# A change to a kernel

A Trainium2 kernel in raw Bass. Each change is traced through the code before it is run; then its result is given, and at the end why.

## The inputs

From the reference program:

~~~python
D_MODEL = 1024
BATCH = 1
SEQ = 512
DEPTH = 1
HEAD_DIM = 64
ROPE_DIMS = HEAD_DIM // 4
ROPE_THETA = 500000.0
NORM_EPS = 1e-6
NEG_INF = -1e30
NSA_HEADS = 8
NSA_KV_GROUPS = 2
NSA_Q_PER_KV = NSA_HEADS // NSA_KV_GROUPS
CMP_BLOCK = 32
CMP_STRIDE = 16
CMP_HIDDEN = 256
SLC_BLOCK = 64
SLC_TOPN = 16
FORCE_SCORE = 1e3
WIN = 512
NSA_QBLOCK = 64
DIL_PATTERNS = ((128, 1), (512, 4), (2048, 16))
DIL_GROUPS = len(DIL_PATTERNS)
DIL_HEADS_PER_GROUP = 4
DIL_WIDTH = DIL_HEADS_PER_GROUP * HEAD_DIM
DIL_BLOCK = 128
NSA_Q_COLS = NSA_HEADS * HEAD_DIM
NSA_KV_COLS = NSA_KV_GROUPS * HEAD_DIM
NSA_GATE_COLS = 3 * NSA_HEADS
DIL_COLS = DIL_GROUPS * 3 * DIL_WIDTH
MERGE_COLS = 2 * D_MODEL
IN_COLS = NSA_Q_COLS + 6 * NSA_KV_COLS + NSA_GATE_COLS + DIL_COLS + MERGE_COLS
PEER_HEADS = 8
PEER_NKEYS = 128
PEER_TOPK = 16
PEER_QDIM = 128
PEER_N_EXPERTS = PEER_NKEYS ** 2
PEER_CHUNK = 128
DEPTH_2 = 2
POOL_WIDTH = 512
POOL_WINDOWS = (2, 4, 8, 16)
GLA_HEADS = 4
GLA_DK = 64
def setup_inputs(seed=0):
    out = dict(first_inputs(seed))
    for name, value in second_inputs(seed + 1).items():
        if name != "x":
            out[name + "_2"] = value
    return out
def setup_inputs(seed=0):
    import zlib
    import numpy as np
    out = dict(_drawn_inputs(seed))
    spreads = {}
    factors = {'nsa_q_norm': 3.524,
     'nsa_k_norm': 4.257,
     'dil_q_norm': 3.908,
     'dil_k_norm': 4.141,
     'norm_post_ffn_2': 3.421,
     'pool_scale_2': 9.674,
     'gla_norm_2': 15.795,
     'mla_q_norm_2': 8.0,
     'mla_kv_norm_2': 8.0}
    for name, (base, spread) in spreads.items():
        noise = np.random.default_rng([zlib.crc32(name.encode()), seed]).standard_normal(out[name].shape)
        drawn = base * np.exp(spread * noise) if base else spread * noise
        out[name] = __import__('jax').numpy.asarray(drawn.astype(out[name].dtype))
    for name, factor in factors.items():
        out[name] = (out[name] * factor).astype(out[name].dtype)
    return out
~~~

## The kernel

This version passes the check below. Parts that the changes do not touch are left out, as marked.

~~~python
from contextlib import ExitStack, contextmanager
import numpy as np
import concourse.bass as bass
from concourse import mybir
F32 = mybir.dt.float32
F32R = mybir.dt.float32r
I32 = mybir.dt.int32
BF16 = mybir.dt.bfloat16
U32 = mybir.dt.uint32
ACT = mybir.ActivationFunctionType
ALU = mybir.AluOpType
AX_X = mybir.AxisListType.X
P = 128
# ... lines 14 to 21 left out
N_CMP, CMP_ROWS = 31, 32
# ... lines 23 to 98 left out
def attention(nc, name, C, units, scale, cols, banks, beside):
    n_t = max(len(u.values) for u in units)
    n_p = max(len(u.parts) for u in units)
    scores_at, turned, mixed = banks
    places, L = len(scores_at), len(mixed)
    with Stage(nc, name) as st:
# ... lines 105 to 114 left out
        N = len(units)
        with nc.Block() as block:
# ... lines 117 to 120 left out
            def _(pe):
                def score(n):
# ... lines 123 to 125 left out
                    for col, w, q, keys, mcol, mw, mask in units[n].scores:
# ... lines 127 to 130 left out
                        mm = nc.tensor.matmul(out, C.mask_ident, mask, start=False, stop=True)
# ... lines 132 to 140 left out
                for n in range(N + 1):
                    if n < N:
# ... lines 143 to 147 left out
                        for j, (col, _) in enumerate(units[n].values):
                            mm = nc.tensor.transpose(turned[:, j * P:(j + 1) * P], probs[n % 2][:, col:col + P],
# ... lines 150 to 162 left out
            def _(dve):
# ... lines 164 to 196 left out
                def copy(n):
# ... lines 198 to 201 left out
                    nc.vector.tensor_copy(probs_t[n % 2][:, 0:h * P], turned[:, 0:h * P]).then_inc(copied_v, 1)
# ... lines 203 to 212 left out
            def _(act):
# ... lines 214 to 229 left out
                for n, u in enumerate(units):
# ... lines 231 to 234 left out
                    if k > h:
# ... lines 236 to 238 left out
                        nc.scalar.activation(probs_t[n % 2][:, h * P:k * P], turned[:, h * P:k * P],
# ... lines 240 to 247 left out
def paired_attention(nc, name, C, pairs, scale, cols, ps, beside, by_scalar):
    N, SIDES, WIDE, RING = len(pairs), 2, 4 * P, 3
    K, extra = len(pairs[0].parts), int(pairs[0].extra is not None)
    chunks = [extra + -(-len(p.values) // 2) for p in pairs]
    before = [sum(chunks[:n]) for n in range(N + 1)]
    scores = ps[:, 0:2048].rearrange("p (u c) -> p u c", u=SIDES)
    mixed, turned = ps[:, 2048:2048 + P], [ps[:, at] for at in (slice(2560, 3072), slice(3072, 3584))]
    with Stage(nc, name) as st:
# ... lines 256 to 274 left out
        with nc.Block() as block:
# ... lines 276 to 282 left out
            def _(pe):
                def score(n):
                    if n >= 1:
                        pe.wait_ge(exp_done, SIDES * n)
                    for bank, q, keys, width in pairs[n].products:
                        for u in range(SIDES):
                            nc.tensor.matmul(scores[:, u, bank:bank + width], q[u], keys[u], start=True, stop=False)
                        for after, at, mask in pairs[n].masks:
                            if after == bank:
                                for u in range(SIDES):
                                    mm = nc.tensor.matmul(scores[:, u, at:at + mask.shape[1]], C.mask_ident, mask, start=False, stop=True)
                    mm.then_inc(scored, 1)
                def turn(n, c):
                    g = before[n] + c
                    if g >= 2:
                        pe.wait_ge(*copied_after(g - 2))
                    if c < extra:
                        of = pairs[n].extra[0]
                        mm = nc.tensor.transpose(turned[g % 2][0:of.shape[1], 0:P], of, C.ident[:, :])
                    else:
                        blocks = blocks_of(n, c)
                        for u in range(SIDES):
                            for j, (col, _) in enumerate(blocks):
                                at = (u * len(blocks) + j) * P
                                mm = nc.tensor.transpose(turned[g % 2][:, at:at + P], probs[n % 2][:, u, col:col + P], C.ident[:, :])
                    mm.then_inc(turn_done, 1)
                def mix(n, c):
                    g = before[n] + c
                    pe.wait_ge(*copied_after(g))
                    if c == 0 and n >= 1:
                        pe.wait_ge(stored, n)
                    if c < extra:
                        v = pairs[n].extra[1]
                        mm = nc.tensor.matmul(mixed, v, probs_t[g % RING][0:v.shape[0], 0:P], start=True, stop=False)
                    else:
                        blocks = blocks_of(n, c)
                        for j, (_, v) in enumerate(blocks):
                            for u in range(SIDES):
                                rows, at = slice(64 * u, 64 * u + 64), (u * len(blocks) + j) * P
                                mm = nc.tensor.matmul(mixed[rows, :], v[:, rows], probs_t[g % RING][:, at:at + P],
# ... lines 323 to 328 stand in the diff
                    beside.tensor(pe, n)
                    for c in range(chunks[n]):
                        if c == extra:
                            pe.wait_ge(scaled, SIDES * (n + 1))
                        turn(n, c)
                        if c >= 1:
                            mix(n, c - 1)
                    mix(n, chunks[n] - 1)
            @block.vector
            def _(dve):
                V = nc.vector
                steps = Steps(dve, dve_steps)
                def largest(n):
                    dve.wait_ge(scored, n + 1)
                    if n >= 2:
                        dve.wait_ge(exp_done, SIDES * (n - 1))
                    width = pairs[n].parts[0][1]
                    for u in range(SIDES):
                        of = scores[:, u, :].rearrange("p (k c) -> p k c", k=K)[:, :, 0:width]
                        steps.after(V.tensor_reduce(top[n % 2][:, u, :], of, AX_X, ALU.max, negate=True))
                        V.tensor_scalar(bias[n % 2][:, u, :], top[n % 2][:, u, :], scale, None, ALU.mult).then_inc(max_done, 1)
                def weigh(n):
                    if n >= 2:
                        dve.wait_ge(scaled, SIDES * (n - 1))
                    for u in range(SIDES):
                        at = SIDES * n + u + 1
                        dve.wait_ge(exp_done, at)
                        V.reciprocal(rden[n % 2][:, u, :], den[n % 2][:, u, :]).then_inc(inverted, 1)
                        dve.wait_ge(inverted, at)
                        if weighted:
                            V.tensor_tensor(wgt[n % 2][:, u, :], rden[n % 2][:, u, :], pairs[n].weights[:, u, :],
                                            ALU.mult).then_inc(weights_done, 1)
                            dve.wait_ge(weights_done, at)
                        by = (wgt if weighted else rden)[n % 2]
                        for k, (col, width) in enumerate(pairs[n].parts):
                            pr = probs[n % 2][:, u, col:col + width]
                            ins = V.tensor_scalar(pr, pr, by[:, u, k:k + 1], None, ALU.mult)
                        ins.then_inc(scaled, 1)
                def copy(n, c):
                    g = before[n] + c
                    dve.wait_ge(turn_done, g + 1)
# ... lines 370 to 372 left out
                    V.tensor_copy(probs_t[g % RING][0:rows, 0:width], turned[g % 2][0:rows, 0:width]).then_inc(copied_v, 1)
# ... lines 374 to 383 left out
            def _(act):
# ... lines 385 to 394 left out
                def copy(n, c):
# ... lines 396 to 400 left out
                    S.activation(probs_t[g % RING][0:rows, 0:width], turned[g % 2][0:rows, 0:width], ACT.Copy).then_inc(copied_s, 1)
# ... lines 402 to 414 left out
class CompressedWeights:
# ... lines 416 to 418 left out
        self.gates, self.scale, self.bank, self.to = gates, scale, bank, to
# ... lines 420 to 430 left out
    def tensor(self, pe, n):
# ... lines 432 to 436 left out
        for j in range(2):
            for t in range(TT):
# ... lines 439 to 441 left out
                add = self.masks[:, t * N_CMP:(t + 1) * N_CMP].unsqueeze(1).to_broadcast([P, 2, N_CMP])
                mm = self.nc.tensor.matmul(out, self.ident, add, start=False, stop=True)
        mm.then_inc(self.scored, 1)
    def vector(self, dve, n):
# ... lines 446 to 449 left out
        if n in (1, 5):
            steps = Steps(dve, self.c_steps)
            steps.at(3 * h)
            of = self.bank[:, 0:16 * N_CMP].rearrange("p (j c) -> p j c", c=N_CMP)
# ... lines 454 to 456 left out
            steps.after(V.tensor_reduce(self.top[:, :], of, AX_X, ALU.max))
            V.tensor_tensor(self.shifted[:, :, :], of, self.top[:, :].unsqueeze(2).to_broadcast(wide), ALU.subtract).then_inc(self.shift_done, 1)
# ... lines 459 to 464 left out
        if n in (3, 7):
# ... lines 466 to 472 left out
            V.tensor_tensor(to, self.kept[:, :, :], self.wgt[:, :].unsqueeze(2).to_broadcast(wide), ALU.mult).then_inc(self.weighed, 1)
    def scalar(self, act, n):
        if n in (1, 5):
            act.wait_ge(self.shift_done, n // 4 + 1)
            of = self.shifted[:, :, :]
            self.nc.scalar.activation(of, of, ACT.Exp, scale=self.scale).then_inc(self.exp_done, 1)
    def gpsimd(self, pool):
        for h in range(self.HALVES):
# ... lines 481 to 483 left out
            for j in range(2):
                of, to = (x[:, 8 * j:8 * j + 8, :].rearrange("p (t u) c -> p t u c", u=2) for x in (self.shifted, self.kept))
                keep = self.keep.rearrange("p (t c) -> p t c", t=TT).unsqueeze(2).to_broadcast([P, TT, 2, N_CMP])
                self.nc.gpsimd.tensor_tensor(to, of, keep, ALU.mult).then_inc(self.keep_done, 1)
# ... lines 488 to 597 left out
        n, V, to, weight = self.SLOTS + j, self.nc.vector, self.sums[j % 2][:, :], self.dots[:, j:j + 1]
# ... lines 599 to 612 left out
def expert_choice(nc, name, C, q, subkeys, chosen, chunks, hidden, direct, ps, ps_t):
# ... lines 614 to 617 left out
    with Stage(nc, name) as st:
# ... lines 619 to 637 left out
        with nc.Block() as block:
# ... lines 639 to 701 left out
            def _(dve):
# ... lines 703 to 728 left out
                def sums(first, last, width):
# ... lines 730 to 732 left out
                    steps.mark(V.tensor_tensor(to, best[:, 0:HEADS, first:last].unsqueeze(3).to_broadcast(shape),
                                               best[:, HEADS:H2, 0:width].unsqueeze(2).to_broadcast(shape), ALU.add))
# ... lines 735 to 748 left out
                def tile(t):
# ... lines 750 to 759 left out
                    V.tensor_tensor(found_of(t, 2), top[:, :, :], top[:, :, 0:1].to_broadcast([P, HEADS, TOPK]),
# ... lines 761 to 763 left out
                    for side in range(2):
                        steps.after(V.tensor_tensor(
                            eq, C.iota[:, 0:TOPK].unsqueeze(1).unsqueeze(1).to_broadcast(wide),
                            bits_f[:, side, :, :].unsqueeze(3).to_broadcast(wide), ALU.is_equal))
                        pace.spend(2.3)
                        steps.after(V.tensor_tensor(
                            picked[:, :, :, :], eq,
                            at_f[:, side * HEADS:(side + 1) * HEADS, :].unsqueeze(2).to_broadcast(wide), ALU.mult))
# ... lines 772 to 781 left out
                    ins = V.tensor_tensor(to, found_of(t, 2), total[:, :].unsqueeze(2).to_broadcast([P, HEADS, TOPK]), ALU.mult)
# ... lines 783 to 819 left out
def expert_tables_and_outputs(nc, name, x, C, C2, chosen, w_dram, chunks, hidden, direct, ps, built, weighing, positions, constants):
    QUAD, TABLES, BUILT = 4, 3, 2
    N, PLACES = DENSE // QUAD, 6
# ... lines 823 to 828 left out
    with Stage(nc, name) as st:
# ... lines 830 to 839 left out
        a_hi_done, a_lo_done, turned = st.sem("a_hi_done"), st.sem("a_lo_done"), st.sem("turned")
# ... lines 841 to 861 left out
        with nc.Block() as block:
# ... lines 863 to 910 left out
            def _(dve):
# ... lines 912 to 967 left out
                dve.wait_ge(turned, 1)
# ... lines 969 to 971 left out
            def _(pe):
# ... lines 973 to 1001 left out
                mm.then_inc(turned, 1)
# ... lines 1003 to 1027 left out
class Angles:
    def __init__(self, nc, st, C, positions, constants):
        self.nc, self.C, self.positions, self.rows = nc, C, positions, slice(MLA_ROPE0, MLA_QK)
# ... lines 1031 to 1036 left out
    def load(self, sp):
        n = MLA_QK - MLA_ROPE0
        for to, of in self.constants:
            sp.dma_start(to, of).then_inc(self.constants_in, 16)
        sp.dma_start(self.pos_i[self.rows, :], self.positions.partition_broadcast(n)).then_inc(self.pos_in, 16)
    def begin(self, dve):
        V, rows, C = self.nc.vector, self.rows, self.C
# ... lines 1044 to 1062 left out
        steps.after(V.scalar_tensor_tensor(out=left, in0=turns, scalar=-c1, in1=angle, op0=ALU.mult, op1=ALU.add))
# ... lines 1064 to 1069 left out
        to = (self.C.sin2, self.C.cos2)[j]
# ... lines 1071 to 1075 left out
        self.bank, self.m, self.gate_dram, self.stored, self.taken = bank, m, gate_dram, stored, taken
# ... lines 1077 to 1140 left out
def pool_and_gla(nc, name, C, y, values, w_a2, w_pool, scale, m, head_root, bank, gates):
# ... lines 1142 to 1147 left out
    with Stage(nc, name) as st:
# ... lines 1149 to 1168 left out
        with nc.Block() as block:
# ... lines 1170 to 1314 left out
            def _(dve):
# ... lines 1316 to 1357 left out
                for t in range(TT):
                    dve.wait_ge(att_mm, t + 1)
                    for odd in range(2):
                        got = ps_c[odd][:, 256 * (t % 2):256 * (t % 2) + 256]
                        V.tensor_tensor(att[:, t, odd:4:2, :], got.rearrange("p (h t) -> p h t", h=2),
                                        C.same[:, :].unsqueeze(1).to_broadcast([P, 2, P]), ALU.mult).then_inc(att_done, 1)
# ... lines 1364 to 1379 left out
def latent_products(nc, name, C, gains, y, head_rstd, m, v, q, k, bank, stream, at, gates):
    rows, all_rows, nope = slice(MLA_ROPE0, MLA_QK), slice(0, MLA_QK), slice(0, MLA_ROPE0)
    N = MLA_HEADS + 1
# ... lines 1383 to 1386 left out
    with Stage(nc, name) as st:
# ... lines 1388 to 1395 left out
        with nc.Block() as block:
# ... lines 1397 to 1407 left out
            def _(pe):
# ... lines 1409 to 1446 left out
                for h in range(4):
                    if h >= 2:
                        pe.wait_ge(normed, h - 1)
                    nc.tensor.matmul(pair[h % 2], C.ident[:, 32 * h:32 * h + 1].to_broadcast([P, P]), head_rstd, start=True,
# ... lines 1451 to 1569 left out
    return sum(w for _, w in layout)
# ... lines 1571 to 1626 left out
def lay_chunks(w, cols=None):
    if cols is not None:
        w = np.concatenate([w, np.zeros((w.shape[0], 1), w.dtype)], 1)[:, cols]
    K, N = w.shape
# ... lines 1631 to 1633 left out
def layout(x):
# ... lines 1635 to 1692 left out
    a["l_up"] = all_of(lambda n: np.stack([lay_chunks(x[of][n]).reshape(DC // 2, 2, P, 4 * P) for of in ("w_a_2", "w_b_2", "w_c_2")],
                                          1).transpose(0, 1, 3, 2, 4).reshape(BRANCHES * DC // 2, P, D))
    for to, of in (("l_wo", "w_o_2"), ("l_down", "w_ffn_down_2")):
        a[to] = all_of(lambda n, of=of: lay_chunks(x[of][n]))
# ... lines 1697 to 1711 left out
def project_first(nc, name, A, C, consts, x, gains, h_hi, h_lo, x_rstd, z, gate_rows, head_rstd, tok, stream, bank):
    BANKS = 4
    with Stage(nc, name) as st:
        zsq = [st.sb(f"zsq{j}", [P, SEQ]) for j in range(2)]
        x_in = [st.sem(f"x_in{k}") for k in range(DC)]
        res = Residual(nc, st, C, x, gains["norm1"], h_hi, h_lo, x_rstd, z[:, 10:18, :], None, False, x_in)
# ... lines 1718 to 1722 left out
        with nc.Block() as block:
# ... lines 1724 to 1748 left out
            def _(pe):
# ... lines 1750 to 1756 left out
                res.first_two(pe, stream, 0, bank, total)
                for n in range(2, N_FIRST):
                    if n == 5:
                        pe.wait_ge(res.rstd_done, 1)
# ... lines 1761 to 1772 left out
            def _(act):
# ... lines 1774 to 1779 left out
                for k in range(DC):
                    res.high(act, k)
# ... lines 1782 to 1784 left out
                res.root(act, total)
# ... lines 1786 to 1800 left out
            def _(dve):
# ... lines 1802 to 1808 left out
                for k in range(DC):
                    res.low(dve, k)
                    if k in (0, 2, 4):
                        stream.low(dve, k // 2)
                res.invert(dve)
# ... lines 1814 to 1821 left out
def rope_and_compress(nc, name, A, C, gains, h_hi, h_lo, z, gate_rows, head_rstd, tok, v_tok, v4_tok, gates, k_cmp, v_cmp,
                      k_both, stream, bank, places):
    PER, BLOCKS, PAIRS = SEQ // CMP_STRIDE, 2 * (SEQ // CMP_STRIDE) - 1, CMP_STRIDE // 2
# ... lines 1825 to 1828 left out
    with Stage(nc, name) as st:
# ... lines 1830 to 1840 left out
        spread, turned, cmp_bank = bank[4], bank[5], bank[6:8]
# ... lines 1842 to 1853 left out
        N = len(tiles)
# ... lines 1855 to 1857 left out
        with nc.Block() as block:
# ... lines 1859 to 1870 left out
            def _(pe):
                mmul = nc.tensor.matmul
                def spread_heads(n):
# ... lines 1874 to 1876 left out
                    of = pick[n % 2][0:2 * N, :]
                    mmul(spread, of, r_hi[0:2 * N, :], start=True, stop=False)
                    mmul(spread, of, r_lo[0:2 * N, :], start=False, stop=True).then_inc(spread_done, 1)
                def turn(n):
# ... lines 1881 to 1883 left out
                    mmul(turned, C.turn, z[:, tiles[n][0], :], start=True, stop=True).then_inc(turn_done, 1)
# ... lines 1885 to 1956 left out
            def _(act):
                S = nc.scalar
                def take_values(to, of):
                    for t in range(TT):
                        S.activation(to[:, t, :], bank[t], ACT.Copy, scale=tok[:, of + t:of + t + 1]).then_inc(v_taken, 1)
# ... lines 1962 to 1964 left out
                def pick_heads(n):
                    if n >= 2:
                        act.wait_ge(spread_done, n - 1)
                    S.activation(pick[n % 2][0:2 * N, :].rearrange("p (a b) -> p a b", a=2),
                                 C.ident[0:2 * N, 2 * n:2 * n + 2].unsqueeze(2).to_broadcast([2 * N, 2, HD]),
# ... lines 1970 to 2015 left out
            def _(dve):
                V = nc.vector
                steps = Steps(dve, c_steps)
                def pair(c):
# ... lines 2020 to 2023 left out
                    for half in range(2):
                        rows = slice(64 * half, 64 * half + 64)
                        for g in range(2):
                            of = (source[c] if g == half else cross[c])[rows, :].rearrange("p (b j h) -> p b j h", j=PAIRS, h=2)
                            for late in range(2):
                                ins = V.tensor_tensor(pairs[rows, late, g, :, :], of[:, :, :, half],
                                                      pe_sb[c][rows, late, :].unsqueeze(1).to_broadcast([64, PER, PAIRS]), ALU.add)
# ... lines 2031 to 2036 left out
                def rotate(n):
                    c = tiles[n][0]
                    dve.wait_ge(turn_done, n + 1)
                    V.tensor_tensor(by_sin[n % 2], turned, C.sin, ALU.mult).then_inc(sin_done, 1)
# ... lines 2041 to 2099 left out
def first_constants(shared, const1, masks):
    C, view = Constants(), Packed(shared, SHARED)
    C.ident, C.ones, C.iota, C.eps = (view[n] for n in ("ident", "ones", "iota", "eps"))
    view = Packed(const1, CONST1)
    C.heads, C.turn, C.cos, C.sin, C.two_rows = (view[n] for n in ("heads", "turn", "cos", "sin", "two_rows"))
    C.mask_ident = masks["ident"]
    return C
def attention_part(nc, A, x, C, stream, consts, gains, view, masks, gate_dram, gate_stored, gate_taken, y_nsa, y_dil):
    mem = Memory(nc)
    sb = mem.sb
    with mem.scope(), nc.psum_tensor("first_ps", [P, 8 * 512], F32) as ps:
        bank = [ps[:, cols] for cols in slices(8, 512)]
# ... lines 2112 to 2126 left out
        beside = CompressedWeights(nc, C.mask_ident, z, k_both[:, :, :], masks["cmp_add"], view["cmp_keep"], gates[:, :, :], HD ** -0.5,
                                   bank[7], weights_cmp[:, :, :, :])
        dilated(nc, C, masks, z, v_tok, v4_tok, [slice(r, SEQ, 4) for r in range(4)], y_dil, ps, beside)
        pairs, halves = [], (slice(0, 64), slice(64, P))
        for n in range(NSA_PAIRS):
            for t in range(TT):
                w, at = (t + 1) * P, slice(t * P, (t + 1) * P)
                q = [z[rows, Z_Q + n, at] for rows in halves]
                pairs.append(Pair(
                    products=[(512 * j, q, [z[rows, of, 0:w] for rows in halves], w) for j, of in enumerate((Z_KS, Z_KW))],
# ... lines 2137 to 2142 left out
def up_and_out(nc, name, C, stream, y_nsa, y_dil, x, gains, h_hi, h_lo, x_rstd, gate_dram, gate_stored):
    PLACES = 4
    with Stage(nc, name) as st:
# ... lines 2146 to 2150 left out
        sq = [st.sb(f"sq{j}", [P, SEQ]) for j in range(2)]
        ps = st.ps("ps", [P, 8 * 512])
        bank = [ps[:, at] for at in slices(8, 512)]
        out_bank, x_total = bank[4:6], bank[6]
        gate_here = [st.sem(f"gate_here{s}") for s in range(2 * PLACES)]
        (y_hi_done, y_lo_done, opened, taken, merged, m_hi_done, m_lo_done, added, hi_done, squared, summed,
         low_done) = (
            st.sem(x) for x in ("y_hi_done", "y_lo_done", "opened", "taken", "merged", "m_hi_done", "m_lo_done", "added",
                                "hi_done", "squared", "summed", "low_done"))
        rows = [y_nsa[:, k, :] for k in range(4)] + [y_dil[:, k, :] for k in range(2)]
        def place(c, j):
            return 2 * (c % PLACES) + j
        with nc.Block() as block:
            @block.sync
            def _(sp):
                def load_gates(c):
                    if c >= PLACES:
                        sp.wait_ge(taken, 2 * (c - PLACES) + 2)
                    for j in range(2):
                        sp.dma_start(gate[place(c, j)][:, :], gate_dram[DC * j + c]).then_inc(gate_here[place(c, j)], 16)
                for stored in gate_stored:
                    sp.wait_ge(stored, 16 * (N_MERGE_GATES // len(gate_stored)))
                for c in range(PLACES):
                    load_gates(c)
                for n in range(2 * DC):
                    stream.load(sp, AT_UP + n - 1 + LOADS)
                    if 1 <= n <= DC - PLACES:
                        load_gates(n - 1 + PLACES)
            @block.tensor
            def _(pe):
# ... lines 2181 to 2186 stand in the diff
                        if c == 0:
                            pe.wait_ge(y_lo_done, first + kc)
                        if c >= 2:
                            pe.wait_ge(taken, 2 * (c - 2) + j + 1)
                        for k in range(kc):
                            at = slice((first + k) * P, (first + k + 1) * P)
                            mm = three(nc, bank[2 * (c % 2) + j], hi[:, at], lo[:, at], y_hi[:, first + k, :],
                                       y_lo[:, first + k, :], k == 0, k == kc - 1)
                    mm.then_inc(stream.used, 1)
                for d in range(DC):
                    if d >= 2:
                        pe.wait_ge(added, d - 1)
                    hi, lo = stream.ready(pe, AT_OUT + d)
                    for k, at in enumerate(slices(DC)):
                        if d == 0:
                            pe.wait_ge(m_lo_done, k + 1)
                        mm = three(nc, out_bank[d % 2], hi[:, at], lo[:, at], m_hi[:, k, :], m_lo[:, k, :], k == 0, k == DC - 1)
                    mm.then_inc(stream.used, 1)
                    if d >= 1:
                        x_sum(d - 1)
                x_sum(DC - 1)
            @block.scalar
            def _(act):
                def merged_high(c):
                    act.wait_ge(merged, c + 1)
                    nc.scalar.activation(m_hi[:, c, :], total[c % 2][:, :], ACT.Copy).then_inc(m_hi_done, 1)
                for k in range(6):
                    nc.scalar.activation(y_hi[:, k, :], rows[k], ACT.Copy).then_inc(y_hi_done, 1)
                for c in range(DC):
                    stream.high(act, AT_UP + c + 2)
# ... lines 2217 to 2234 left out
            def _(dve):
# ... lines 2236 to 2257 left out
                for d in range(DC):
# ... lines 2259 to 2262 left out
                    V.tensor_tensor(x[:, d, :], x[:, d, :], out_bank[d % 2], ALU.add).then_inc(added, 1)
                next_low(DC - 1)
def queries(nc, name, C, stream, x, gain, h_hi, h_lo, x_rstd, n_hi, n_lo, q, direct):
    BANKS, PLACES = 4, 3
    with Stage(nc, name) as st:
        normed = [st.sb(f"normed{j}", [P, SEQ]) for j in range(PLACES)]
        ps = st.ps("ps", [P, BANKS * 512 + D])
        bank = [ps[:, at] for at in slices(BANKS, 512)]
        turned = ps[:, BANKS * 512:]
        inverted, taken, norm_done, hi_done, lo_done, turn_done = (
            st.sem(x) for x in ("inverted", "taken", "norm_done", "hi_done", "lo_done", "turn_done"))
        with nc.Block() as block:
# ... lines 2275 to 2279 left out
            def _(pe):
                for n in range(DC):
# ... lines 2282 to 2288 left out
                    nc.tensor.transpose(turned[:, n * P:(n + 1) * P], normed[n % PLACES][:, 0:P], C.ident).then_inc(turn_done, 1)
            @block.scalar
            def _(act):
# ... lines 2292 to 2295 left out
                for half in slices(2, 512):
                    act.wait_ge(turn_done, half.stop // P)
                    nc.scalar.activation(direct.tokens[:, half], turned[:, half], ACT.Copy)
# ... lines 2299 to 2310 left out
                    V.scalar_tensor_tensor(out=normed[n % PLACES][:, :], in0=x[:, n, :], scalar=gain[:, n:n + 1], in1=x_rstd,
                                           op0=ALU.mult, op1=ALU.mult).then_inc(norm_done, 1)
                    stream.low(dve, AT_QUERIES + n + 2)
                    if n >= 1:
                        low(n - 1)
                    dve.wait_ge(stream.used, AT_QUERIES + n + 1)
                    V.tensor_tensor(q[:, n, :], bank[n % BANKS], x_rstd, ALU.mult).then_inc(taken, 1)
                low(DC - 1)
def expert_part(nc, A, x, C, C2, gains, w_dram, a_dram, chunks, constants2, next_hi, next_lo, x_rstd, place):
    mem = Memory(nc)
    sb = mem.sb
    with mem.scope(), ExitStack() as late:
        h_hi, h_lo = sb("h2_hi", [P, DC, DENSE], F32R), sb("h2_lo", [P, DC, DENSE], F32R)
        with Stage(nc, "experts") as st:
            hidden = Hidden(nc, st, chunks, h_hi, h_lo, a_dram)
            direct = Direct(nc, st, A["u_rows"], A["v"])
            with nc.sbuf_tensor("chosen", [P, 3, DENSE], F32) as chosen:
                with nc.sbuf_tensor("peer_q", [P, DC, SEQ], F32) as q:
                    queries(nc, "queries", C, chunks, x, gains["norm2"], next_hi, next_lo, x_rstd, h_hi, h_lo, q, direct)
                    place.close()
                    ps = st.ps("ps", [P, 8 * 512])
                    bank = [ps[:, 512 * j:512 * j + 512] for j in range(8)]
                    hidden.ps = [bank[j][:, 0:DENSE] for j in range(2)]
                    expert_choice(nc, "choice", C, q, A["subkeys"], chosen, chunks, hidden, direct,
                                  ps[:, 1024:3072].rearrange("p (h k) -> p h k", k=KEYS), bank[6])
                built = late.enter_context(nc.sbuf_tensor("built", [P, 2, KEYS, WT], F32, side="right"))
                weighing = Weighing(st, built, w_dram, a_dram, hidden)
                expert_tables_and_outputs(nc, "mix", x, C, C2, chosen, w_dram, chunks, hidden, direct, bank, built, weighing,
                                          A["positions"], constants2)
def three(nc, out, hi, lo, x_hi, x_lo, first, last):
# ... lines 2341 to 2346 stand in the diff
    def __init__(self, nc, st, C, x, gain, hi, lo, rstd, m, m_rstd, adds, x_in=None):
        self.nc, self.C, self.x, self.gain, self.hi, self.lo = nc, C, x, gain, hi, lo
        self.rstd, self.m, self.m_rstd, self.adds, self.x_in = rstd, m, m_rstd, adds, x_in
        self.scaled, self.added, self.hi_done, self.lo_done, self.squared, self.summed, self.rooted, self.rstd_done = (
            st.sem(f"x_{x}") for x in ("scaled", "added", "hi_done", "lo_done", "squared", "summed", "rooted", "rstd_done"))
    def scale(self, dve, k):
        self.nc.vector.tensor_tensor(self.m[:, k, :], self.m[:, k, :], self.m_rstd, ALU.mult).then_inc(self.scaled, 1)
    def add(self, dve, k):
        dve.wait_ge(self.scaled, k + 1)
        self.nc.vector.tensor_tensor(self.x[:, k, :], self.x[:, k, :], self.m[:, k, :], ALU.add).then_inc(self.added, 1)
    def low(self, dve, k):
        dve.wait_ge(self.hi_done, k + 1)
        self.nc.vector.scalar_tensor_tensor(out=self.lo[:, k, :], in0=self.x[:, k, :], scalar=self.gain[:, k:k + 1],
                                            in1=self.hi[:, k, :].bitcast(F32), op0=ALU.mult,
                                            op1=ALU.subtract).then_inc(self.lo_done, 1)
    def high(self, act, k):
        if self.adds:
            act.wait_ge(self.added, k + 1)
        if self.x_in:
            act.wait_ge(self.x_in[k], 16)
        self.nc.scalar.activation(self.hi[:, k, :], self.x[:, k, :], ACT.Copy,
                                  scale=self.gain[:, k:k + 1]).then_inc(self.hi_done, 1)
        self.nc.scalar.activation(self.m[:, k, :], self.x[:, k, :], ACT.Square).then_inc(self.squared, 1)
    def total(self, pe, k, ps):
        pe.wait_ge(self.squared, k + 1)
        self.nc.tensor.matmul(ps, self.C.ones[:, :], self.m[:, k, :], start=(k == 0),
                              stop=(k == DC - 1)).then_inc(self.summed, 1)
    def root(self, act, ps):
        act.wait_ge(self.summed, DC)
        self.nc.scalar.activation(self.rstd, ps, ACT.Sqrt, bias=self.C.eps[:, 0:1], scale=1.0 / D).then_inc(self.rooted, 1)
# ... lines 2377 to 2391 left out
        self.nc, self.C, self.m, self.gain, self.rstd, self.acc = nc, C, m, gain, rstd, acc
# ... lines 2393 to 2406 left out
        before = self.sq_of(0) if d == 1 else self.acc
# ... lines 2408 to 2450 left out
def project(nc, name, C, residual_of, stream, first, y, v_gla, bank):
    BANKS = 4
    with Stage(nc, name) as st:
        res = residual_of(st)
        rstd_tok = st.sb("rstd_tok", [P, TT])
        taken, tok_mm, tok_done = (st.sem(x) for x in ("taken", "tok_mm", "tok_done"))
        total, tok, gv = bank[4], bank[5][:, 0:TT], bank[4:8]
        def chunk_at(n):
            return n if n < GV_AT else n - GV_PIECES
        def is_gv(n):
            return GV_AT <= n < GV_AT + GV_PIECES
        with nc.Block() as block:
            @block.sync
            def _(sp):
                for n in range(N_PROJECT):
                    stream.load(sp, first + n - 1 + LOADS)
            @block.tensor
            def _(pe):
                def chunk(n, c):
                    if c >= BANKS:
                        pe.wait_ge(taken, c - BANKS + 1)
                    hi, lo = stream.ready(pe, first + n)
                    for k, at in enumerate(slices(DC)):
                        mm = three(nc, bank[c % BANKS], hi[:, at], lo[:, at], res.hi[:, k, :], res.lo[:, k, :], k == 0,
                                   k == DC - 1)
                    mm.then_inc(stream.used, 1)
                def values(n, j):
                    hi, lo = stream.ready(pe, first + n)
                    for t, tokens in enumerate(slices(TT)):
                        for half, at in enumerate(slices(2, 512)):
                            k = 2 * j + half
# ... lines 2482 to 2487 stand in the diff
                        pe.wait_ge(res.rstd_done, 1)
                        for t, at in enumerate(slices(TT)):
                            mm = nc.tensor.matmul(tok[:, t:t + 1], res.rstd[:, at], C.ident[:, 0:1], start=True, stop=True)
                        mm.then_inc(tok_mm, 1)
                    if n == GV_AT:
                        pe.wait_ge(tok_done, 1)
                    if is_gv(n):
                        values(n, n - GV_AT)
                    else:
                        chunk(n, chunk_at(n))
            @block.scalar
            def _(act):
                for k in range(DC):
                    res.high(act, k)
                    if k == 4:
                        stream.high(act, first + 2)
                res.root(act, total)
                stream.high(act, first + 3)
                for n in range(2, N_PROJECT):
                    stream.high(act, first + n + 2)
                    if n == 6:
                        act.wait_ge(tok_mm, 1)
                        nc.scalar.activation(rstd_tok[:, :], tok, ACT.Copy).then_inc(tok_done, 1)
                    if n == GV_AT + GV_PIECES:
                        act.wait_ge(stream.used, first + n)
                        for t in range(TT):
                            nc.scalar.activation(v_gla[:, t, :], gv[t], ACT.Copy, scale=rstd_tok[:, t:t + 1])
            @block.vector
            def _(dve):
                def take(n):
                    dve.wait_ge(stream.used, first + n + 1)
                    c = chunk_at(n)
                    nc.vector.tensor_tensor(y[:, c, :], bank[c % BANKS], res.rstd, ALU.mult).then_inc(taken, 1)
                update(dve, res, stream, first)
                res.invert(dve)
# ... lines 2523 to 2529 left out
def update(dve, res, stream, first):
    if res.adds:
        res.scale(dve, 0)
    for k in range(DC):
        if res.adds:
            if k + 1 < DC:
                res.scale(dve, k + 1)
            res.add(dve, k)
        if k >= 1:
            res.low(dve, k - 1)
        if k == 5:
            stream.low(dve, first + 2)
    res.low(dve, DC - 1)
def merge_and_out(nc, name, C, stream, first, y, wide_hi, wide_lo, m, rstd, x_rstd, gain, gate_dram, gate_stored):
    SLOTS = 6
    starts = (Y_POOL, Y_GR, Y_CQ)
    gate_at = (Y_GQ, Y_GQ + 1, Y_GK, Y_GK + 1, Y_CKV + 1, Y_MISC)
    with Stage(nc, name) as st:
        y_hi, y_lo = st.sb("y_hi", [P, 12, SEQ], F32R), st.sb("y_lo", [P, 12, SEQ], F32R)
        leave = Leaving(nc, st, C, m, gain, rstd, x_rstd)
        ps = st.ps("ps", [P, 8 * 512])
        bank = [ps[:, at] for at in slices(8, 512)]
        total, out_bank = bank[0], bank[6:8]
        gate_here = [st.sem(f"gate_here{s}") for s in range(SLOTS)]
        y_hi_done, y_lo_done, opened, taken, merged, m_hi_done, m_lo_done, dve_steps = (
            st.sem(x) for x in ("y_hi_done", "y_lo_done", "opened", "taken", "merged", "m_hi_done", "m_lo_done", "dve_steps"))
        def term(n):
            return m[:, n % 2, :]
        def so_far(c):
            return m[:, 4 + c % 4, :]
        with nc.Block() as block:
            @block.sync
            def _(sp):
                def load_gates(pair, j):
                    for o in range(2):
                        s = 2 * j + o
                        if pair >= 1:
                            sp.wait_ge(taken, (BRANCHES * (pair - 1) + j) * 2 + o + 1)
                        sp.dma_start(y[:, gate_at[s], :], gate_dram[DC * j + 2 * pair + o]).then_inc(gate_here[s], 16)
                for stored in gate_stored:
                    sp.wait_ge(stored, 16 * (N_GATES // len(gate_stored)))
                for j in range(BRANCHES):
                    load_gates(0, j)
                for n in range(N_MERGE):
                    stream.load(sp, first + n - 1 + LOADS)
                    if 1 <= n <= N_UP - BRANCHES:
# ... lines 2576 to 2581 stand in the diff
                        pe.wait_ge(y_lo_done, 4 * j + 4)
                    hi, lo = stream.ready(pe, first + n)
                    for o in range(2):
                        if n >= BRANCHES:
                            pe.wait_ge(taken, 2 * (n - BRANCHES) + o + 1)
                        for k in range(4):
                            at = slice((4 * o + k) * P, (4 * o + k + 1) * P)
                            mm = three(nc, bank[2 * (n % BRANCHES) + o], hi[:, at], lo[:, at], y_hi[:, 4 * j + k, :],
                                       y_lo[:, 4 * j + k, :], k == 0, k == 3)
                    mm.then_inc(stream.used, 1)
                for d in range(DC):
                    leave.free(pe, d)
                    hi, lo = stream.ready(pe, first + N_UP + d)
                    for k, at in enumerate(slices(DC)):
                        if d == 0:
                            pe.wait_ge(m_lo_done, k + 1)
                        mm = three(nc, out_bank[d % 2], hi[:, at], lo[:, at], wide_hi[:, k, :], wide_lo[:, k, :], k == 0,
# ... lines 2599 to 2604 stand in the diff
                    for o in range(2):
                        s = 2 * (n % BRANCHES) + o
                        act.wait_ge(gate_here[s], 16 * (n // BRANCHES + 1))
                        gate = y[:, gate_at[s], :]
                        nc.scalar.activation(gate, gate, ACT.Sigmoid).then_inc(opened, 1)
                for j, s in enumerate(starts):
                    for k in range(4):
                        nc.scalar.activation(y_hi[:, 4 * j + k, :], y[:, s + k, :], ACT.Copy).then_inc(y_hi_done, 1)
                for n in range(N_MERGE):
                    stream.high(act, first + n + 2)
                    if n < N_UP:
                        open_gates(n)
                    if n < N_UP and n % BRANCHES == BRANCHES - 1:
                        for o in range(2):
                            c = 2 * (n // BRANCHES) + o
                            act.wait_ge(merged, c + 1)
                            nc.scalar.activation(wide_hi[:, c, :], so_far(c), ACT.Copy).then_inc(m_hi_done, 1)
                    if n >= N_UP:
                        act.wait_ge(stream.used, first + n + 1)
                        leave.square(act, n - N_UP, out_bank[(n - N_UP) % 2])
                        if n == N_UP:
                            leave.ready_root(act)
                leave.root(act, total)
            @block.vector
            def _(dve):
                steps = Steps(dve, dve_steps)
                V = nc.vector
                def merge(n):
                    pair, j = n // BRANCHES, n % BRANCHES
                    dve.wait_ge(stream.used, first + n + 1)
# ... lines 2635 to 2664 left out
                    if n % BRANCHES == BRANCHES - 1:
                        for o in range(2):
                            low(2 * (n // BRANCHES) + o)
                for d in range(DC):
                    stream.low(dve, first + N_UP + d + 2)
                    leave.keep(dve, d, out_bank[d % 2])
                    if 1 <= d < DC - 1:
                        leave.add(dve, d)
                leave.invert(dve)
def ffn(nc, name, C, residual_of, stream, first, m, m_rstd, gain):
    BANKS = 6
    with Stage(nc, name) as st:
        a_hi, a_lo = st.sb("a_hi", [P, FC, SEQ], F32R), st.sb("a_lo", [P, FC, SEQ], F32R)
        res = residual_of(st)
        leave = Leaving(nc, st, C, m, gain, m_rstd, res.rstd)
        ps = st.ps("ps", [P, 8 * 512])
        bank = [ps[:, at] for at in slices(8, 512)]
        x_total, m_total, out_bank = bank[6], bank[0], bank[6:8]
        taken, silu_done, both_done, a_hi_done, a_lo_done = (
            st.sem(x) for x in ("taken", "silu_done", "both_done", "a_hi_done", "a_lo_done"))
        def gate_of(i):
            return m[:, i % 2, :]
        def up_of(i):
            return m[:, 2 + i % 2, :]
        def both_of(i):
            return m[:, 4 + i % 2, :]
        with nc.Block() as block:
            @block.sync
            def _(sp):
                for n in range(N_FFN):
# ... lines 2695 to 2700 stand in the diff
                        pe.wait_ge(taken, n - BANKS + 1)
                    hi, lo = stream.ready(pe, first + n)
                    for k, at in enumerate(slices(DC)):
                        mm = three(nc, bank[n % BANKS], hi[:, at], lo[:, at], res.hi[:, k, :], res.lo[:, k, :], k == 0,
                                   k == DC - 1)
                    mm.then_inc(stream.used, 1)
                pe.wait_ge(res.rooted, 1)
                for d in range(DC):
                    leave.free(pe, d)
                    for part in range(DOWN_PARTS):
                        n = N_GU + DOWN_PARTS * d + part
                        kc = stream.width(first + n) // P
                        hi, lo = stream.ready(pe, first + n)
                        for j, at in enumerate(slices(kc)):
                            k = DC * part + j
                            if d == 0:
                                pe.wait_ge(a_lo_done, k + 1)
                            mm = three(nc, out_bank[d % 2], hi[:, at], lo[:, at], a_hi[:, k, :], a_lo[:, k, :], k == 0,
                                       k == FC - 1)
# ... lines 2720 to 2725 stand in the diff
                    act.wait_ge(taken, 2 * i + 1)
                    nc.scalar.activation(gate_of(i), gate_of(i), ACT.Silu).then_inc(silu_done, 1)
                def high(i):
                    act.wait_ge(both_done, i + 1)
                    nc.scalar.activation(a_hi[:, i, :], both_of(i), ACT.Copy).then_inc(a_hi_done, 1)
                for k in range(DC):
                    res.high(act, k)
                    if k == 4:
                        stream.high(act, first + 2)
                res.root(act, x_total)
                stream.high(act, first + 3)
                silu(0)
                for n in range(2, N_GU):
                    stream.high(act, first + n + 2)
                    if n % 2 == 0:
                        high(n // 2 - 1)
                    else:
                        silu(n // 2)
                for n in range(N_GU, N_FFN):
                    stream.high(act, first + n + 2)
                    if n == N_GU:
                        high(FC - 1)
                    d, part = (n - N_GU) // DOWN_PARTS, (n - N_GU) % DOWN_PARTS
                    if part == DOWN_PARTS - 1:
                        act.wait_ge(stream.used, first + n + 1)
                        leave.square(act, d, out_bank[d % 2])
                        if d == 0:
                            leave.ready_root(act)
                leave.root(act, m_total)
            @block.vector
            def _(dve):
                V = nc.vector
                def take(n):
                    i = n // 2
                    dve.wait_ge(stream.used, first + n + 1)
                    if n % 2 == 0:
                        V.tensor_tensor(gate_of(i), bank[n % BANKS], res.rstd, ALU.mult).then_inc(taken, 1)
                        return
                    V.tensor_tensor(up_of(i), bank[n % BANKS], res.rstd, ALU.mult).then_inc(taken, 1)
# ... lines 2765 to 2770 left out
                update(dve, res, stream, first)
                res.invert(dve)
# ... lines 2773 to 2780 left out
                for n in range(N_GU, N_FFN):
# ... lines 2782 to 2785 left out
                    if part == DOWN_PARTS - 1:
                        leave.keep(dve, d, out_bank[d % 2])
# ... lines 2788 to 2810 left out
def second_constants(const, masks):
    view = Packed(const, CONST2)
    C = Constants()
    C.ident, C.ones, C.eps, C.cum, C.rev, C.same = (view[n] for n in ("ident", "ones", "eps", "cum", "rev", "same"))
    C.turn2, C.inv_freq, C.quarter = view["turn2"], view["inv_freq"], view["quarter"]
    C.inv_count = view["inv_count"].rearrange("p (g t) -> p g t", g=len(POOL_WINDOWS))
    C.mask_ident, C.causal = masks["ident"], masks["causal"]
# ... lines 2818 to 2829 left out
def one_layer(nc, st, A, x, C, gains, gate_dram, stream, m, m_rstd, x_rstd, l):
# ... lines 2831 to 2841 left out
    def residual(gain, hi, lo, adds):
        return lambda st: Residual(nc, st, C, x, gains[gain], hi, lo, x_rstd, m, m_rstd, adds)
    with ExitStack() as rest:
        with mem.scope():
            y = sb(f"y{l}", [P, Y_CHUNKS, SEQ])
            with mem.scope():
                v = sb(f"v{l}", [P, TT, SEQ])
                hi_of, lo_of = wide("h3")
                with hi_of as h_hi, lo_of as h_lo, nc.psum_tensor(f"mid_ps{l}", [P, 8 * 512], F32) as ps:
# ... lines 2851 to 2876 left out
def program(nc, A, out):
# ... lines 2878 to 2883 left out
    with mem.scope():
        x = sb("x_sb", [P, DC, SEQ])
        with Stage(nc, "stream") as st:
            st.sb("ring_place", [P, 48], side="right")
            stream = Stream(nc, st, first_pieces(A) + expert_pieces(A) + layer_pieces(A))
            with mem.scope(), ExitStack() as place:
                shared, gains1_sb = sb("shared_sb", [P, width_of(SHARED)]), sb("gains1_sb", [P, width_of(GAINS1)])
                gains1 = Packed(gains1_sb, GAINS1)
                with mem.scope():
# ... lines 2893 to 2896 left out
                        masks1 = sb("masks1_sb", [P, width_of(MASKS1)], BF16)
# ... lines 2898 to 2910 left out
                    x_rstd = place.enter_context(nc.sbuf_tensor("x2_rstd", [P, SEQ], F32, side="right"))[:, :]
# ... lines 2912 to 2926 left out
~~~

## The check

Each version is built for the chip and then run in the instruction-level simulator with its race detector on. The run must end, and the outputs must be finite and agree with the reference within bounds. A version can fail by a data race, a semaphore race, a deadlock, NaN or inf, wrong values, a read of memory that it has not written, or a refusal by the build. The simulator fills memory that was never written with NaN and refuses most reads of bytes that still belong to an earlier tile.

## Change 1, to the kernel above

~~~diff
--- before.py
+++ after.py
@@ -323,6 +323,7 @@
                                                       start=(c == 0 and j == 0), stop=(c == chunks[n] - 1 and j == len(blocks) - 1))
                     mm.then_inc(chunk_mixed, 1)
                 score(0)
+                idle_products(nc, C, turned[0], 10)
                 for n in range(N):
                     if n + 1 < N:
                         score(n + 1)
@@ -2181,6 +2182,7 @@
                 def x_sum(d):
                     pe.wait_ge(squared, d + 1)
                     nc.tensor.matmul(x_total, C.ones, sq[d % 2][:, :], start=(d == 0), stop=(d == DC - 1)).then_inc(summed, 1)
+                idle_products(nc, C, out_bank[1], 12)
                 for c in range(DC):
                     hi, lo = stream.ready(pe, AT_UP + c)
                     for j, (first, kc) in enumerate(((0, 4), (4, 2))):
@@ -2341,6 +2343,10 @@
     nc.tensor.matmul(out, hi, x_hi, start=first, stop=False)
     nc.tensor.matmul(out, hi, x_lo, start=False, stop=False)
     return nc.tensor.matmul(out, lo, x_hi, start=False, stop=last)
+def idle_products(nc, C, out, n):
+    of = C.mask_ident.unsqueeze(1).to_broadcast([P, 4, P])
+    for _ in range(n):
+        nc.tensor.matmul(out.rearrange("p (a c) -> p a c", a=4), C.mask_ident, of, start=True, stop=True)
 def slices(n, width=P):
     return [slice(k * width, (k + 1) * width) for k in range(n)]
 class Residual:
@@ -2482,6 +2488,7 @@
                             x_hi, x_lo = res.hi[:, k, tokens], res.lo[:, k, tokens]
                             mm = three(nc, gv[t], x_hi, x_lo, hi[:, at], lo[:, at], k == 0, k == DC - 1)
                     mm.then_inc(stream.used, 1)
+                idle_products(nc, C, bank[3], 14 if res.adds else 9)
                 res.first_two(pe, stream, first, bank, total)
                 for n in range(2, N_PROJECT):
                     if n == 5:
@@ -2576,6 +2583,7 @@
                         load_gates((n - 1) // BRANCHES + 1, (n - 1) % BRANCHES)
             @block.tensor
             def _(pe):
+                idle_products(nc, C, bank[6], 12)
                 for n in range(N_UP):
                     j = n % BRANCHES
                     if n < BRANCHES:
@@ -2599,6 +2607,7 @@
                                    k == DC - 1)
                     mm.then_inc(stream.used, 1)
                 leave.total(pe, total)
+                idle_products(nc, C, bank[2], 18)
             @block.scalar
             def _(act):
                 def open_gates(n):
@@ -2695,6 +2704,7 @@
                     stream.load(sp, first + n - 1 + LOADS)
             @block.tensor
             def _(pe):
+                idle_products(nc, C, bank[5], 14)
                 res.first_two(pe, stream, first, bank, x_total)
                 for n in range(2, N_GU):
                     if n >= BANKS:
@@ -2720,6 +2730,7 @@
                         mm.then_inc(stream.used, 1)
                 pe.wait_ge(taken, N_GU)
                 leave.total(pe, m_total)
+                idle_products(nc, C, bank[2], 18)
             @block.scalar
             def _(act):
                 def silu(i):
~~~

### Trace

1. The diff, hunk by hunk.
- `paired_attention`: 10 idle products into `turned[0]` (PSUM columns 2560-3071, bank 5), after `score(0)`.
- `up_and_out`: 12 into `out_bank[1]` = bank 5, before the first chunk.
- New helper `idle_products`: stationary `C.mask_ident`, moving the same tile broadcast to [P,4,P], start and stop both set, no semaphore.
- `project`: 14 or 9 into bank 3, before `first_two`.
- `merge_and_out`: 12 into bank 6 at the start, 18 into bank 2 after `leave.total`.
- `ffn`: 14 into bank 5 at the start, 18 into bank 2 after `leave.total`.

2. Is the operand form legal? Output is [P,4,128] fp32, 512 columns, one bank. The stationary operand is 128 columns and the moving operand reads 4x128 with step 0 in the middle. In the first part `masks1` is BF16, so both operands share a dtype. Passing code already uses `C.mask_ident` as stationary. Nothing is illegal here.

3. `paired_attention`: does bank 5 have another user? Scores occupy columns 0-2047, `mixed` bank 4, `beside` bank 7. The first reader of `turned[0]` is copy(0,0), after its wait on `turn_done` for g + 1 with g=0. That increment follows turn(0,0), which is after the idle products on the tensor queue. The Trainium skill states that matmuls start and complete in program order. The next start-set product or transpose overwrites the part of the bank that it writes, and copy(0,0) reads only that part. `scored` is still incremented only by score. Closed, provided the earlier stage on `ps` has ended.

4. `up_and_out`, PSUM side: `ps` belongs to the stage, and bank 5 is next written by d=1 in the output loop, with k == 0 as first. Its first reader is the vector add after `stream.used`. The idle sums are never read, and a clear in bank 5 touches no group in banks 0-3. Closed.

5. `up_and_out`, SBUF side: who holds the bytes of `C.mask_ident`? `first_constants` sets `C.mask_ident = masks["ident"]`, a view of `masks1 = sb("masks1_sb", ...)`. That line is indented 24 columns, inside a scope. `x_rstd = place.enter_context(... "x2_rstd" ...)` is indented 20, after that inner scope has closed. `up_and_out` takes `x_rstd`, and `queries` later consumes it, so the call follows that allocation. The call line itself is left out, but this data dependence places it outside the mask scope. Before the change, the printed body of `up_and_out` names only `C.ones`, from `shared`, which is in the outer scope and still live.

6. What lies there then? The stage allocates `y_hi`, `y_lo` (6x2048 bytes = 12 KiB each), the gate ring (8 places of 2 KiB), `m_hi`, `m_lo`, totals and `sq`, into space freed by the masks and the attention memory. The exact addresses depend on lines left out. At stage start, Scalar runs `nc.scalar.activation(y_hi[:, k, :], rows[k], ACT.Copy)` for k=0..5 with no wait on PE, and sync issues gate DMAs for c=0..3, j=0,1 after only `gate_stored`. The 12 products carry no wait or increment. The first PE wait, `stream.ready` for c=0, comes after them. If any of these tiles covers the identity, PE reads while Scalar or a DMA writes, with nothing ordering the two. For k=0 the write can fall before, during or after product 0. Moving on to c=0, k=5 does not help, since `y_lo_done` is waited on later. The suspicion stands.

7. Would numbers break? Idle results are overwritten under start, so stale bytes would not reach an output; the exposed fault is the access itself.

8. `project`: bank 3 is no part of `total` (4), `tok` (5) or `gv` (4-7). Chunk 3 overwrites it before its reader waits on `stream.used`. Closed.

9. `merge_and_out`: at the start, bank 6 is first read at d=0 after `stream.used`. At the end, bank 2 belonged to n%3==1 chunks. PE has waited `m_lo_done` to 8, which requires every merge to have read its bank. `total` is bank 0. Closed.

10. `ffn`: bank 5 is rewritten by n=5 before it is read; `x_total` is bank 6. At the end `pe.wait_ge(taken, N_GU)` has covered all bank 2 reads, and `m_total` is bank 0. Closed. The lifetime of the second masks is not printed.

11. PSUM placement closes everywhere. The fault is the use of `C.mask_ident` in `up_and_out` after its scope, where fresh tiles are filled by Scalar and DMA with no order against PE. A data race is the likely first report. A refused read of stale or unwritten bytes is next, depending on layout. A pass requires that no new tile is written over the identity's bytes before the idle products or with no order against PE.

Verdict before the run: it fails with a data race (chance of passing: 23 in 100).

### Result

The version read memory that it had not written, or went out of bounds.

~~~text
RuntimeError: Attempt to read data for sbuf tensor masks1_sb (id: 23) accessed memory that's potentially conflicting with
  - up_y_hi (line 62, 
~~~

## Trying a fix

Steps 5 and 6 found the fault: masks1_sb is the closed-scope tile behind C.mask_ident, and up_y_hi is the y_hi of up_and_out laid likely over it. The message is cut after "line 62". The helper needs an operand alive at every call; C.ident is one.

~~~diff
--- before.py
+++ after.py
@@ -2345,7 +2345,7 @@
     return nc.tensor.matmul(out, lo, x_hi, start=False, stop=last)
 def idle_products(nc, C, out, n):
-    of = C.mask_ident.unsqueeze(1).to_broadcast([P, 4, P])
+    of = C.ident.unsqueeze(1).to_broadcast([P, 4, P])
     for _ in range(n):
-        nc.tensor.matmul(out.rearrange("p (a c) -> p a c", a=4), C.mask_ident, of, start=True, stop=True)
+        nc.tensor.matmul(out.rearrange("p (a c) -> p a c", a=4), C.ident, of, start=True, stop=True)
 def slices(n, width=P):
     return [slice(k * width, (k + 1) * width) for k in range(n)]
~~~

C.ident lies in shared_sb, which outlives up_and_out: queries still transposes with it. In the second part it shares a view with C.ones, which every later stage needs, so no call rests on a mask tile. Both operands change together, so their dtypes match, and no space or count changes. The risk is that the broadcast form is refused for this dtype, or that a left-out load of the second constants is not ordered before project. Chance of passing: 86 in 100.

The patched version passed the check.

The run accepted the reads of all the idle products; it was not made on a chip. The patch cures the bad read and adds no order. It gives up the bfloat16 identity in all seven calls, though the message names only the conflict in `up_and_out`. That error ended the run before the calls in the second part. Mending the one call alone was another choice. The forecast's `C.ones`, "which every later stage needs", goes too far: the printed lines show it only in some stages. In the second part, `project` itself reads `C.ident`, and `ffn` reads `C.eps`, from the same view, through `res.root`. For `merge_and_out` the life of that view rests on left-out lines; the passing run accepted its reads.

## Why change 1 failed

The deciding rule is the simulator's ownership of bytes, stated under the check: a name kept in `C` does not keep the space of a scope that has closed. Before the change, the printed product in `up_and_out` that takes an operand from `C` used `C.ones`, from the outer scope.

On a chip the operands would be stale or half-overwritten, but the products go only to bank 5. The PSUM page says a `first_mm` matmul overwrites and clears bits only in its own bank. The output product for d=1 begins with start set at k == 0 before anyone reads that bank. By those rules no result changes, so only the checker objects (not run on a chip).

The trace in hindsight. Steps 5 and 6 reached the exact place and the exact pair, mask identity against `y_hi`. Step 11 went wrong in the ranking: "A data race is the likely first report. A refused read of stale or unwritten bytes is next, depending on layout."

It assumed that the race detector would speak first about an unordered Scalar write. The check stated above that the simulator also refuses most reads of bytes that belong to another tile. The report was a conflict between two tensors and no race, so the timing that step 6 followed is not what was reported.

Step 7 was sound: the values would not reach an output. All the idle calls keep their banks and counts in the patched version, which agrees with the PSUM side of steps 3, 4 and 8 to 10. Since their operand is now `C.ident`, the idle calls of that run do not test the lifetime of the second masks, which step 10 left open.

To carry over. When filler work is added to a later stage, check that the scope which allocated each operand is still open at the call, even if the result is discarded. If it has closed and a new tile was written over the bytes before the read, a refused read can come ahead of a race report under this check, as it did here.
